# A change to a kernel

A Trainium2 kernel in raw Bass. Each change is traced through the code before it is run; then its result is given, and at the end why.

## The inputs

From the reference program:

~~~python
D_MODEL = 1024
BATCH = 1
SEQ = 1024
DEPTH = 1
MIX_WIDTH = D_MODEL // 2
HG_KEY_DIM = 128
HG_HEADS = MIX_WIDTH // HG_KEY_DIM
HG_VAL_DIM = MIX_WIDTH // HG_HEADS
HG_KEY_WIDTH = HG_HEADS * HG_KEY_DIM
HG_WIDTH = HG_HEADS * HG_VAL_DIM
HG_CHUNK = 64
DIFF_HEAD_DIM = 64
DIFF_HEADS = MIX_WIDTH // (2 * DIFF_HEAD_DIM)
DIFF_QK_WIDTH = DIFF_HEADS * 2 * DIFF_HEAD_DIM
DIFF_V_WIDTH = DIFF_HEADS * 2 * DIFF_HEAD_DIM
Q_BLOCK = 128
IN_WIDTH = 2 * HG_KEY_WIDTH + 2 * HG_WIDTH + 2 * DIFF_QK_WIDTH + 2 * DIFF_V_WIDTH + 2 * D_MODEL
RMS_EPS = 1e-6
kernel_name = "hybrid_hgrn2_diffattn_gated_block"
_drawn_inputs = setup_inputs
def setup_inputs(seed: int = 0) -> dict:
    key = jax.random.key(seed)
    ks = jax.random.split(key, 20)
    f32 = jnp.float32
    n = lambda k, shape, s: jax.random.normal(k, shape, f32) * s
    return {
        "x": n(ks[0], (BATCH, SEQ, D_MODEL), 1.0),
        "c": n(ks[1], (BATCH, D_MODEL), 1.0),
        "w_ada": n(ks[2], (DEPTH, D_MODEL, 3 * D_MODEL), D_MODEL ** -0.5),
        "b_ada": n(ks[3], (DEPTH, 3 * D_MODEL), 0.01),
        "g_pre": 1.0 + n(ks[4], (DEPTH, D_MODEL), 0.02),
        "g_post": 1.0 + n(ks[5], (DEPTH, D_MODEL), 0.02),
        "w_in": n(ks[6], (DEPTH, D_MODEL, IN_WIDTH), D_MODEL ** -0.5),
        "lb_logits": n(ks[7], (DEPTH + 1, HG_KEY_WIDTH), 0.5),
        "hg_norm_gain": 1.0 + n(ks[8], (DEPTH, HG_WIDTH), 0.02),
        "lambda_q1": n(ks[9], (DEPTH, DIFF_HEAD_DIM), 0.1),
        "lambda_k1": n(ks[10], (DEPTH, DIFF_HEAD_DIM), 0.1),
        "lambda_q2": n(ks[11], (DEPTH, DIFF_HEAD_DIM), 0.1),
        "lambda_k2": n(ks[12], (DEPTH, DIFF_HEAD_DIM), 0.1),
        "diff_norm_gain": 1.0 + n(ks[13], (DEPTH, DIFF_V_WIDTH), 0.02),
        "w_branch_a": n(ks[14], (DEPTH, HG_WIDTH, D_MODEL), HG_WIDTH ** -0.5),
        "w_branch_b": n(ks[15], (DEPTH, DIFF_V_WIDTH, D_MODEL), DIFF_V_WIDTH ** -0.5),
        "w_out": n(ks[16], (DEPTH, D_MODEL, D_MODEL), D_MODEL ** -0.5),
    }
def setup_inputs(seed=0):
    import zlib
    import numpy as np
    out = dict(_drawn_inputs(seed))
    spreads = {}
    factors = {'b_ada': 3.826,
     'g_pre': 3.243,
     'g_post': 13.595,
     'hg_norm_gain': 31.342,
     'lambda_q1': 27.691,
     'lambda_k1': 41.558,
     'lambda_k2': 37.352,
     'diff_norm_gain': 38.007,
     'lambda_q2': 8.0}
    for name, (base, spread) in spreads.items():
        noise = np.random.default_rng([zlib.crc32(name.encode()), seed]).standard_normal(out[name].shape)
        drawn = base * np.exp(spread * noise) if base else spread * noise
        out[name] = __import__('jax').numpy.asarray(drawn.astype(out[name].dtype))
    for name, factor in factors.items():
        out[name] = (out[name] * factor).astype(out[name].dtype)
    return out
~~~

## The kernel

This version passes the check below. Parts that the changes do not touch are left out, as marked.

~~~python
from contextlib import ExitStack
import numpy as np
import concourse.bass as bass
from concourse import mybir
ALU = mybir.AluOpType
ACT = mybir.ActivationFunctionType
AX_X = mybir.AxisListType.X
F32 = mybir.dt.float32
F32R = mybir.dt.float32r
I32 = mybir.dt.int32
P = 128
D = 1024
S = 1024
KT = D // P
NT = S // P
# ... lines 16 to 18 left out
LEVELS = [1, 2, 4, 8, 16, 32, 64]
# ... lines 20 to 40 left out
ADDED = (M2, M7, M3)
def tile_of(g, j):
    r, pair = divmod(g, 4)
    if r < HEADS:
        return PAIRS[pair][j], r
    return ("ma" if r == HEADS else "mb"), 2 * pair + j
def at_product(r, kind_pair, x):
    return PROD * (4 * r + kind_pair) + x
def use(n):
    return n - 6
def slot(v):
    return v % 4 if v < 8 else (v - 8) % 3
def ring_at(v):
    return v - 3 if v < 11 else v - 2
def high_on_act(g):
    return g >= 2
def act_highs(v):
    return v - use(2 * PROD)
def pool_highs(v):
    return v
def act_reads(n):
    return sum((m % PROD) in COPIED for m in range(n + 1))
def dve_reads(n):
    return sum((m % PROD) in ADDED for m in range(2 * PROD, n + 1))
SLOTS = 2 * STEPS
ROUND_SLOTS = 2 * ROUND
ROWS = [7, 6, 5, 4, 3, 2, 1, 0]
QK_AT = [2, 7, 12, 17, 22, 27, 32, 36]
EXP_AT = [4, 9, 14, 19, 24, 29, 34, 37]
COMB_AT = [6, 11, 16, 21, 26, 31, 35, 39]
TR_AT = [(8, 9), (13, 14), (18, 19), (23, 24), (28,), (33,), (37,), (41,)]
PV_AT = [11, 16, 21, 26, 30, 35, 39, 43]
DVT_AT = (0, 3)
SSB_AT = (34, 50)
# ... lines 75 to 81 stand in the diff
GATEA_0, MULA_0 = (30, 33), (31, 34)
SUM_HIGH_AT = {16: M6, 20: M5, 24: M7, 28: M4}
SUM_LOW_AT = {17: M6, 21: M5, 26: M7, 30: M4}
EVICT_AT = {19: (2, 0), 23: (2, 1), 27: (3, 0), 29: (3, 1)}
SECOND = [2, 3, 4, 7, 0, 1, 5, 6]
GATE_BUF = [0, 1, 0, 1, 0, 2, 0, 2]
GATE_SUM_AT = [4 * ROUND_SLOTS + e for e in (12, 13, 23, 24, 27, 30, 33, 38)]
GATE_AT = 4 * ROUND_SLOTS + 43
PIECES = [(0, 2), (2, 4), (4, 8)]
def units(m):
    out = []
    for h in range(HEADS):
        s = m - ROUND_SLOTS * (h + 1)
        for name, at in (("dvt", DVT_AT), ("ssb", SSB_AT)):
            out += [(name, h, z) for z in range(2) if s == at[z]]
        for p, i in enumerate(ROWS):
            if s == PV_AT[p]:
                out.append(("pv", h, i))
            if s == QK_AT[p]:
                out.append(("qk", h, i))
            out += [("tr", h, 2 * i + half) for half, at in enumerate(TR_AT[p]) if s == at]
    for h in range(HEADS):
        s = m - ROUND_SLOTS * h
        if s in LEV_AT:
            out.append(("lev", h, LEV_AT.index(s)))
        for name, at in (("vt", VT_AT), ("kt", KT_AT), ("st", ST_AT), ("o", O_AT), ("ssa", SSA_AT)):
            out += [(name, h, z) for z in range(2) if s == at[z]]
    return out
def attention(m, at):
    return [(h, z) for h in range(HEADS) for z in range(len(at)) if m == ROUND_SLOTS * (h + 1) + at[z]]
def recurrence(m, at, first=None):
    return [(h, z) for h in range(HEADS) for z in range(len(at))
            if m == ROUND_SLOTS * h + (first if first and h == 0 else at)[z]]
ORDER = [u for m in range(SLOTS) for u in units(m)]
# ... lines 116 to 123 left out
    return before(u, [k for k, e in BANK_Y.items() if e == "act"])
def y_dve(u):
    return before(u, [k for k, e in BANK_Y.items() if e == "dve"])
# ... lines 127 to 134 left out
def build(nc, x, c, w_ada, b_ada, g_pre, g_post, w_in, lb_logits, hg_norm_gain, lambda_q1, lambda_k1,
          lambda_q2, lambda_k2, diff_norm_gain, w_branch_a, w_branch_b, w_out, out):
    ctx = ExitStack()
    with ctx:
        BLOCK = 4096
        START = SCRATCH + 128
        def block_at(name, at, n=1, dt=F32, shape=None):
            return nc.alloc_sbuf_tensor_at(name, shape or [P, int(n * 1024)], dt, offset=START + int(at * BLOCK))
# ... lines 143 to 214 left out
        masks = [small(f"mask{n}", 64) for n in range(len(LEVELS) - 1)]
# ... lines 216 to 240 left out
        def sem(name):
            return ctx.enter_context(nc.semaphore(name))
# ... lines 243 to 253 left out
        s_rx = sem("s_rx")
        s_rsq = sem("s_rsq")
        s_xna, s_xnb = sem("s_xna"), sem("s_xnb")
        s_xtr = sem("s_xtr")
        s_xt = sem("s_xt")
        s_acc = sem("s_acc")
        s_modp = sem("s_modp")
        s_mod = sem("s_mod")
        s_lb = sem("s_lb")
        s_gain = sem("s_gain")
        s_dv = sem("s_dv")
        s_b, s_bh, s_bl = sem("s_b"), sem("s_bh"), sem("s_bl")
        s_t1, s_t2, s_t3, s_t4 = sem("s_t1"), sem("s_t2"), sem("s_t3"), sem("s_t4")
        s_bhi = [sem(f"s_bhi{m}") for m in range(PROD)]
        s_blo = [sem(f"s_blo{m}") for m in range(PROD)]
        s_wq = [[sem(f"s_wq{z}_{m}") for m in range(4)] for z in range(2)]
        s_whi = sem("s_whi")
        s_whj = sem("s_whj")
        s_wsum = sem("s_wsum")
        s_wlo = sem("s_wlo")
        s_first = sem("s_first")
        s_proj = sem("s_proj")
        s_pja = sem("s_pja")
        s_pjd = sem("s_pjd")
        s_fp = sem("s_fp")
        s_f = sem("s_f")
        s_gs = sem("s_gs")
        s_gm = sem("s_gm")
        s_ms = sem("s_ms")
        s_unit = {n: sem("s_u_" + n) for n in ("ssa", "pv", "tr", "ssb", "vt", "lev", "kt", "dvt", "st", "o", "br", "qk")}
        s_ya = sem("s_ya")
        s_yd = sem("s_yd")
        s_xa = sem("s_xa")
        s_max = sem("s_max")
# ... lines 288 to 294 stand in the diff
        s_rva, s_rvb = sem("s_rva"), sem("s_rvb")
        s_rta, s_rtb = sem("s_rta"), sem("s_rtb")
        s_oah = sem("s_oah")
        s_obh = sem("s_obh")
        s_kept = [sem(f"s_kept{b}") for b in "ab"]
        s_or = [sem(f"s_or{b}") for b in "ab"]
        s_ohi = [sem(f"s_ohi{b}") for b in "ab"]
        s_olo = [sem(f"s_olo{b}") for b in "ab"]
        s_wb = [sem(f"s_wb{z}") for z in range(2)]
        s_wbhi = sem("s_wbhi")
        s_wblo = sem("s_wblo")
        s_bro = sem("s_bro")
        s_ysum = sem("s_ysum")
        s_wo = [sem(f"s_wo{n}") for n in range(4)]
        s_agl = [sem(f"s_agl{n}") for n in range(3)]
        s_agd = sem("s_agd")
        s_gpr = sem("s_gpr")
        s_gps = sem("s_gps")
        s_gp = sem("s_gp")
        s_gb = sem("s_gb")
        s_y2s = sem("s_y2s")
        s_ro = sem("s_ro")
        s_rsqo = sem("s_rsqo")
        s_xr = [sem(f"s_xr{n}") for n in range(4)]
        s_fin = sem("s_fin")
        s_gps_o = sem("s_gps_o")
        s_dsum = sem("s_dsum")
        s_out = [sem(f"s_out{n}") for n in range(2)]
        w_in_v = w_in[0].rearrange("(k p) n -> p k n", p=P)
        x_v = x[0]
        out_v = out[0]
        nc_ok = nc.allow_non_contiguous_dma(reason="columns of small vectors")
        ctx.enter_context(nc_ok)
        block = ctx.enter_context(nc.Block())
# ... lines 329 to 359 left out
        def _(sp_):
# ... lines 361 to 401 left out
            for n, t in enumerate((lambda_q1, lambda_k1, lambda_q2, lambda_k2)):
                sp_.dma_start(lam_in[:, n, :], t.to_broadcast([P, 64])).then_inc(s_lam, 16)
# ... lines 404 to 477 left out
        def _(pool):
            def select(view, pattern, base, mult, fill, op=ALU.is_ge):
                pool.affine_select(out=view, in_=view, compare_op=op, fill=fill, base=base,
                                   pattern=pattern, channel_multiplier=mult).then_inc(s_const, 1)
# ... lines 482 to 489 left out
            for g, m in zip(LEVELS, masks):
                select(m[:, :].rearrange("p (b j) -> p b j", j=g), [[-2 * g, 64 // g], [0, g]], 0, 1, 0.0)
            pool.wait_ge(s_const, done[0])
            for g, m in zip(LEVELS, masks):
# ... lines 494 to 600 left out
        def _(pe):
            def unit(u):
# ... lines 603 to 643 left out
                        pe.wait_ge(s_pjd, dve_reads(at_product(h, 1 if name == "vt" else 2, M3 if n else M2)))
                    for kk in range(4):
                        cc = 4 * n + kk
                        last = pe.transpose(bx[:, kk * P:(kk + 1) * P], stage[:, cc * P:(cc + 1) * P], ident[:, :])
                elif name == "lev":
                    if n == 0:
                        pe.wait_ge(s_f, 2 * h + 2)
                        pe.wait_ge(s_pja, act_reads(at_product(h, 0, M4)))
                        if h:
                            pe.wait_ge(s_pjd, dve_reads(at_product(h, 0, M7)))
                    else:
                        pe.wait_ge(s_upd, 8 * h + n)
                    for cc in range(NT):
                        for z in range(2):
                            zs = slice(cc * P + 64 * z, cc * P + 64 * z + 64)
                            zp = slice(64 * z, 64 * z + 64)
                            if n == 0:
                                last = pe.matmul(by[zp, cc * 64:(cc + 1) * 64], k[:, zs], q[:, zs], start=True, stop=True)
                            elif n < 7:
                                qv = q[:, zs].rearrange("p (b s j) -> p b s j", s=2, j=LEVELS[n - 1])[:, :, 1, :]
                                last = pe.matmul(by[zp, cc * 32:(cc + 1) * 32], k[:, zs], qv, start=True, stop=True)
                            elif z == 0:
                                last = pe.matmul(by[zp, cc * 64:(cc + 1) * 64], k[:, zs],
                                                 q[:, cc * P + 64:(cc + 1) * P], start=True, stop=True)
                elif name == "kt":
                    pe.wait_ge(s_upd, 8 * h + 8)
                    for kk in range(4):
                        cc = 4 * n + kk
                        last = pe.transpose(by[:, kk * P:(kk + 1) * P], k[:, cc * P:(cc + 1) * P], ident[:, :])
                elif name == "st":
                    pe.wait_ge(s_ya, y_act(("kt", h, n)) + 1)
                    for cc in range(4 * n, min(4 * n + 4, NT - 1)):
                        cs = slice(cc * P, (cc + 1) * P)
# ... lines 677 to 682 stand in the diff
                        last = pe.matmul(dst, v_tok[:, cs], sc[:, cs], start=True, stop=(cc == 0))
                        if cc > 0:
                            last = pe.matmul(dst, st[:, (cc - 1) * P:cc * P], q[:, cs], start=False, stop=True)
                elif name == "ssa":
                    pe.wait_ge(s_sqa, 2 * h + n + 1)
                    last = pe.matmul(by[:, :], ones[:, :], k[:, n * HALF:(n + 1) * HALF], start=True, stop=True)
                elif name == "ssb":
                    pe.wait_ge(s_sqb, 2 * h + n + 1)
                    last = pe.matmul(bx[:, :], ones[:, :], (sig, p1)[n][:, 0:HALF], start=True, stop=True)
                last.then_inc(s_unit[name], 1)
            pe.wait_ge(s_const, N_IDENT)
            pe.wait_ge(s_small, 7 * 16)
            pe.transpose(mod_bank[:, 0:VECS], vec_rows[0:VECS, :], ident[0:VECS, 0:VECS]).then_inc(s_vect, 1)
            def x_block(n):
                half, kk = divmod(n, KT)
                if n == 0:
                    pe.wait_ge(s_xna, 4)
                elif n == KT:
                    pe.wait_ge(s_xnb, 4)
                if n == 7:
                    pe.wait_ge(s_xt, 1)
                elif n >= 8:
                    pe.wait_ge(s_xt, n - 3 if n < 11 else n - 2)
                for t in range(4):
                    last = pe.transpose(xt_bank[n][:, t * P:(t + 1) * P],
                                        x_in[:, (4 * half + t) * D + kk * P:(4 * half + t) * D + (kk + 1) * P], ident[:, :])
                last.then_inc(s_xtr, 1)
            def mod_columns(p):
                a, b = PIECES[p]
                pe.wait_ge(s_acc, KT * (p + 1))
                if p:
                    pe.wait_ge(s_mod, p)
                for z in range(2):
# ... lines 716 to 836 left out
            for n in range(4 * KT):
                branch(n)
                if n == 16:
                    pe.wait_ge(s_pja, act_reads(STEPS - 1))
                    pe.wait_ge(s_pjd, dve_reads(STEPS - 1))
                    for e in range(KT):
                        last = pe.matmul(pj[e // 4][:, (e % 4) * P:(e % 4 + 1) * P], gate_col[:, e:e + 1].to_broadcast([P, P]),
# ... lines 844 to 849 left out
        def _(act):
            row = 0
            for v in (c, b_ada, g_pre, g_post, hg_norm_gain, diff_norm_gain, lb_logits):
                rows = v.rearrange("a (k p) -> (a k) p", p=P)
                act.dma_start(vec_rows[row:row + rows.shape[0], :], rows).then_inc(s_small, 16)
                row += rows.shape[0]
# ... lines 856 to 953 left out
                    act.wait_ge(s_ysum, 2 * KT)
                    if t >= 2:
                        act.wait_ge(s_out[t % 2], 32 * (t // 2))
                    act.activation(part(rows_o[t % 2][1], 0), bank[:, :], ACT.Copy).then_inc(s_pja, 1)
                else:
                    name, e = tile_of(g, 1)
                    dst = home(g, 1, 0)
                    if name == "q":
                        act.wait_ge(s_unit["o"], 2 * r)
                    elif name == "hg" and r:
                        act.wait_ge(s_oah, 2 * r)
                    elif name == "dq" and r:
                        act.wait_ge(s_unit["qk"], 16 * r)
                    elif name == "dq":
                        act.wait_ge(s_bl, 16)
                    elif name == "dg" and r:
                        act.wait_ge(s_obh, 2 * r)
                    elif name == "dg":
                        act.wait_ge(s_t3, 1)
                    elif name == "ma":
                        y_free(act, e)
                    elif name == "mb":
                        act.wait_ge(s_obh, 2 * HEADS)
                    act.activation(dst, bank[:, :], ACT.Sigmoid if name == "mb" else ACT.Copy).then_inc(s_pja, 1)
            gates = [0]
            def gate_sig(gate, half):
                if gates[0]:
                    act.wait_ge(s_gm, gates[0])
                act.activation(sig[:, :], part(gate, half), ACT.Sigmoid).then_inc(s_gs, 1)
                gates[0] += 1
            def forget(r, half):
                if r:
                    act.wait_ge(s_unit["ssa"], 2 * r)
# ... lines 987 to 993 stand in the diff
                        act.wait_ge(s_proj, 5)
                    else:
                        act.wait_ge(s_first, 1)
                    act.activation(part(k, half), bank, ACT.Sigmoid, scale=-1.0).then_inc(s_fp, 1)
# ... lines 998 to 1003 stand in the diff
            def merge_gate(g, m, j, half):
                if m == M4:
                    act.wait_ge(s_pja, act_reads(PROD * g + m))
                else:
                    act.wait_ge(s_pjd, dve_reads(PROD * g + m))
                act.activation(home(g, j, half), home(g, j, half), ACT.Sigmoid).then_inc(s_ms, 1)
            def weight_high(n):
                g, m = divmod(n, PROD)
                a11, a12, a21, a22 = w_raw[g % 2]
                v = use(n)
                act.wait_ge(s_proj, ring_at(v))
                sums = 5 * (g - 2)
                if m == M1:
                    act.wait_ge(s_wq[g % 2][0], 16 * (g // 2 + 1))
                elif m == M2:
                    act.wait_ge(s_wq[g % 2][1], 16 * (g // 2 + 1))
                elif m == M4:
                    act.wait_ge(s_wq[g % 2][3], 16 * (g // 2 + 1))
                else:
                    act.wait_ge(s_wsum, sums + {M6: 3, M5: 4, M7: 1, M3: 5}[m])
                raw = {M1: a11, M2: a12, M6: w_sum[slot(v)], M5: a11, M7: a21, M3: a12, M4: a22}[m]
                act.activation(w_hi[slot(v)][:, :], raw[:, :], ACT.Copy).then_inc(s_whj, 1)
            def exps(h, i):
                w = (i + 1) * P
                no = row_no(h, i)
                act.wait_ge(s_max, no + 1)
                act.activation(nm[:, 2 * (i % 2):2 * (i % 2) + 2], mx[:, 0:2], ACT.Copy, scale=-0.125).then_inc(s_nm, 1)
                act.wait_ge(s_nm, no + 1)
                for m in range(2):
                    if m == 0 and no >= 2:
                        act.wait_ge(s_unit["tr"], tr_count(no - 1))
                    if m == 1 and no > 0:
                        act.wait_ge(s_comb, no)
# ... lines 1037 to 1052 left out
                    act.activation(ob[:, n * P:(n + 1) * P], by[:, 0:P], ACT.Copy).then_inc(s_ya, 1)
                elif name == "vt":
                    act.wait_ge(s_unit["vt"], 2 * h + n + 1)
                    act.activation(part(v_tok, n), bx[:, :], ACT.Copy).then_inc(s_xa, 1)
                elif name == "dvt":
                    act.wait_ge(s_unit["dvt"], 2 * h + n + 1)
                    if h == 0:
                        act.wait_ge(s_t3, 1)
                    act.activation(part(va_tok, n), bx[:, :], ACT.Copy).then_inc(s_xa, 1)
                elif name == "kt":
                    act.wait_ge(s_unit["kt"], 2 * h + n + 1)
                    act.activation(part(kt, n), by[:, :], ACT.Copy).then_inc(s_ya, 1)
                elif name == "o":
                    act.wait_ge(s_unit["o"], 2 * h + n + 1)
                    if n == 0 and h:
                        act.wait_ge(s_kept[0], 16 * h)
                    act.activation(part(oa, n), by[:, :], ACT.Copy).then_inc(s_ya, 1)
                elif name == "ssa":
                    act.wait_ge(s_unit["ssa"], 2 * h + n + 1)
                    act.activation(part(rms, n), by[:, :], ACT.Copy, scale=UP * RS / P, bias=EPS * RS).then_inc(s_ya, 1)
                elif name == "ssb":
                    act.wait_ge(s_unit["ssb"], 2 * h + n + 1)
                    if n:
                        act.wait_ge(s_obh, 2 * h + 1)
                    act.activation(sig[:, :], bx[:, :], ACT.Copy, scale=UP * RS / P, bias=EPS * RS).then_inc(s_xa, 1)
            def o_high(b):
                act.wait_ge(s_or[b], 16 * HEADS)
                act.wait_ge(s_proj, use(STEPS - PROD + (M2 if b == 0 else M7)) + 1)
                for h in range(HEADS):
                    act.activation(o_hi[b][:, h * S:(h + 1) * S], o_raw[b][h][:, :], ACT.Copy).then_inc(s_ohi[b], 1)
            def wb_high(m):
                z = m % 2
                act.wait_ge(s_wb[z], 16 * (m // 2 + 1))
                if m >= 2:
# ... lines 1087 to 1094 stand in the diff
                for h, e in attention(m, ROOTB_AT):
                    act.wait_ge(s_rvb, 2 * h + e + 1)
                    act.activation(sig[:, :], sig[:, :], ACT.Sqrt).then_inc(s_rtb, 1)
                if m in EVICT_AT:
                    first_out(*EVICT_AT[m])
                if z == 0 and n > 2 * PROD:
                    event(n - 1)
                if z == 0 and 2 * PROD <= n + 2 < STEPS and high_on_act((n + 2) // PROD):
                    weight_high(n + 2)
                if m < SLOTS:
                    for u in units(m):
                        unit(u)
                for h, e in recurrence(m, GATEA_AT, GATEA_0):
                    if h == 0:
                        act.wait_ge(s_pja, 8)
                        gate_sig(gate_a, 1 - e)
                    elif e == 0:
                        act.wait_ge(s_pjd, dve_reads(at_product(h, 1, M7)))
                        gate_sig(gate_a, 1)
                    else:
                        act.wait_ge(s_pja, act_reads(at_product(h, 1, M4)))
                        gate_sig(gate_a, 0)
                for h, e in attention(m, GATEB_AT):
                    if h and e == 0:
                        act.wait_ge(s_obh, 2 * h)
                    if e == 0:
                        act.wait_ge(s_pjd, dve_reads(at_product(h, 3, M7)))
                        gate_sig(gate_b, 1)
                    else:
                        act.wait_ge(s_pja, act_reads(at_product(h, 3, M4)))
# ... lines 1125 to 1130 stand in the diff
                        merge_gate(g - 1, p, j, half)
                if z == 1 and x in (1, 2, 3, 4) and 4 * (HEADS + 1) <= g < GROUPS:
                    merge_gate(g - 4, *((M2, 0, 0), (M4, 1, 0), (M7, 1, 1), (M3, 0, 1))[x - 1])
                for h, p in attention(m, EXP_AT):
                    exps(h, ROWS[p])
                for h, e in recurrence(m, SQA_AT):
                    act.wait_ge(s_clipa, 2 * h + e + 1)
                    act.activation(part(k, e), part(k, e), ACT.Square, scale=DOWN).then_inc(s_sqa, 1)
                for h, e in recurrence(m, ROOTA_AT):
                    act.wait_ge(s_rva, 2 * h + e + 1)
                    act.activation(part(rms, e), part(rms, e), ACT.Sqrt).then_inc(s_rta, 1)
                for h, e in attention(m, SQB_AT):
                    act.wait_ge(s_clipb, 2 * h + e + 1)
                    t = (sig, p1)[e][:, 0:HALF]
                    act.activation(t, t, ACT.Square, scale=DOWN).then_inc(s_sqb, 1)
                if m in SUM_HIGH_AT:
                    e = SUM_HIGH_AT[m]
                    if e == M6:
                        act.wait_ge(s_t2, 4)
                    elif e == M5:
                        act.wait_ge(s_t1, 4)
                    elif e == M7:
                        act.wait_ge(s_t3, 1)
                    else:
                        act.wait_ge(s_t4, 1)
                    sum_high(e, b_raw[e])
                if m == 59:
                    act.wait_ge(s_lamd, 1)
                    act.activation(lam_exp, lam_sum, ACT.Exp).then_inc(s_lame, 1)
                if m == 2 * (STEPS - PROD + M2 + 3):
                    o_high(0)
                if m == 2 * (STEPS - PROD + M7 + 2):
                    o_high(1)
                if m in (SLOTS - 10, SLOTS - 8):
# ... lines 1165 to 1210 left out
            def square_o(k, src, dst):
                if k:
                    act.wait_ge(s_y2s, k)
                act.activation(sq_o[:, 0:src.shape[-1]], src, ACT.Square, accum_out=dst).then_inc(s_y2s, 1)
# ... lines 1215 to 1245 left out
        def _(dve):
            seq = [0]
            def then(ins):
                seq[0] += 1
                ins.then_inc(s_dv, 1)
                dve.wait_ge(s_dv, seq[0])
# ... lines 1252 to 1256 left out
            then(dve.tensor_tensor(c_silu, c_col, c_sig, ALU.mult))
            dve.tensor_scalar(gain_a, gain_a, RS_HALF, None, ALU.mult)
            dve.tensor_scalar(gain_b, gain_b, (1.0 - LAM_INIT) * RS_HALF, None, ALU.mult).then_inc(s_gain, 1)
            def norm(half):
                dve.wait_ge(s_ssx, 4 * half + 4)
                ts = slice(4 * half, 4 * half + 4)
                then(dve.tensor_scalar(ss_x[:, ts], ss_x[:, ts], RS / D, EPS * RS, ALU.mult, ALU.add))
                dve.reciprocal(r_x[:, ts], ss_x[:, ts]).then_inc(s_rx, 1)
            def scale_x(t):
                x_t = x_in[:, t * D:(t + 1) * D]
                dve.tensor_scalar(x_t, x_t, r_x[:, t:t + 1], None, ALU.mult).then_inc(s_xna, 1)
            def add_ada(p, kk):
# ... lines 1269 to 1272 left out
                if kk == 0:
                    dve.tensor_scalar(part_acc, ada[p][kk][:, :], c_silu[:, 0:1], None, ALU.mult).then_inc(s_acc, 1)
                else:
                    dve.wait_ge(s_acc, KT * p + kk)
                    dve.scalar_tensor_tensor(out=part_acc, in0=ada[p][kk][:, :], scalar=c_silu[:, kk:kk + 1], in1=part_acc,
                                             op0=ALU.mult, op1=ALU.add).then_inc(s_acc, 1)
            def mod_piece(p):
# ... lines 1280 to 1282 left out
                then(dve.tensor_tensor(mod_both[:, :, a:b], psum[:, :, a:b], b_both[:, :, a:b], ALU.add))
                dve.scalar_tensor_tensor(out=mod_s[:, a:b], in0=mod_1[:, a:b], scalar=1.0, in1=pre_col[:, a:b], op0=ALU.add,
                                         op1=ALU.mult).then_inc(s_mod, 1)
# ... lines 1286 to 1360 left out
                if name == "f":
                    dve.wait_ge(s_unit["st"], 2 * r)
                elif name == "q":
                    dve.wait_ge(s_unit["o"], 2 * r)
                elif name == "i" and r:
                    dve.wait_ge(s_unit["dvt"], 2 * r)
                elif name == "i":
                    dve.wait_ge(s_blo[M6], 1)
                elif name == "dv":
                    dve.wait_ge(s_unit["vt"], 2 * (r + 1))
                elif name == "dq" and r:
                    dve.wait_ge(s_unit["qk"], 16 * (r - 1) + 8)
                elif name == "dk" and r:
                    dve.wait_ge(s_unit["qk"], 16 * r)
                elif name in ("dq", "dk"):
                    dve.wait_ge(s_bl, 16)
                elif name == "hg" and r:
                    dve.wait_ge(s_oah, 2 * r)
                elif name == "dg" and r:
                    dve.wait_ge(s_obh, 2 * (r - 1) + 1)
                elif name == "dg":
                    dve.wait_ge(s_t3, 1)
                elif name == "ma":
                    y_free(dve, e)
                elif name == "mb":
                    dve.wait_ge(s_obh, 2 * HEADS)
                dve.wait_ge(s_proj, use(n) + 1)
                dve.wait_ge(s_pja, act_reads({M2: n - 1, M7: n - 1, M3: n - 3}[m]))
                dve.tensor_tensor(home(g, j, half), pj[n % 2][:, :], snap[:, :], ALU.add).then_inc(s_pjd, 1)
            gates = [0]
            def gate_mul(gate, half):
                gates[0] += 1
                dve.wait_ge(s_gs, gates[0])
# ... lines 1394 to 1406 stand in the diff
                    i, w = n, (n + 1) * P
                    no = row_no(h, i)
                    dve.wait_ge(s_unit["qk"], 2 * no + 2)
                    diag = sp[:, :, i * P:(i + 1) * P]
                    both = causal[:, :].rearrange("p (a t) -> p a t", a=1).to_broadcast([P, 2, P])
                    then(dve.tensor_tensor(diag, diag, both, ALU.add))
                    dve.reduce_max(mx[:, 0:2], sp[:, :, 0:w], AX_X).then_inc(s_max, 1)
                elif name == "lev":
                    dve.wait_ge(s_unit["lev"], 8 * h + n + 1)
                    if n == 0:
                        if h:
                            dve.wait_ge(s_unit["o"], 2 * h)
                        for z in range(2):
                            zp = slice(64 * z, 64 * z + 64)
                            dst = sc[zp, :].rearrange("p (c t) -> p c t", c=NT)[:, :, 64 * z:64 * z + 64]
                            src = by[zp, :].rearrange("p (c t) -> p c t", c=NT)
                            eye = ident[zp, 64 * z:64 * z + 64].rearrange("p (a t) -> p a t", a=1)
                            ins = dve.tensor_tensor(dst, src, eye.to_broadcast([64, NT, 64]), ALU.mult)
                        ins.then_inc(s_yd, 1)
# ... lines 1426 to 1431 stand in the diff
                        if g == 64:
                            dst = sc[0:64, :].rearrange("p (c s j) -> p c s j", c=NT, s=2)[:, :, 1, :]
                            ins = dve.tensor_copy(dst, by[0:64, :].rearrange("p (c j) -> p c j", c=NT))
                        else:
                            for z in range(2):
                                zp = slice(64 * z, 64 * z + 64)
                                dst = sc[zp, :].rearrange("p (c y b s j) -> p c y b s j", c=NT, y=2, s=2, j=g)[:, :, z, :, 1, :]
                                mask = masks[n - 1][zp, 32 * z:32 * z + 32].bitcast(I32).rearrange("p (a b j) -> p a b j", a=1, j=g)
# ... lines 1440 to 1449 stand in the diff
                        dve.wait_ge(s_upd, 8 * h + 8)
                    else:
                        dve.wait_ge(s_yd, y_dve(("st", h, 0)) + 1)
                    for cc in range(4 * n, min(4 * n + 4, NT - 1)):
                        dst, src = st[:, cc * P:(cc + 1) * P], by[:, (cc % 4) * P:(cc % 4 + 1) * P]
                        if cc == 0:
                            ins = dve.tensor_copy(dst, src)
                        else:
                            ins = dve.scalar_tensor_tensor(out=dst, in0=st[:, (cc - 1) * P:cc * P], scalar=f128_[:, cc:cc + 1],
                                                           in1=src, op0=ALU.mult, op1=ALU.add)
                        if cc == min(4 * n + 3, NT - 2):
                            ins.then_inc(s_yd, 1)
                        else:
                            then(ins)
            def clip_a(h, n):
                dve.wait_ge(s_ya, y_act(("o", h, n)) + 1)
                dve.tensor_scalar(part(k, n), part(oa, n), BIG, -BIG, ALU.min, ALU.max).then_inc(s_clipa, 1)
            def clip_b(h, e):
                dve.wait_ge(s_ya, y_act(("pv", h, 0 if e else 4)) + 1)
                if e == 0:
                    dve.wait_ge(s_gm, gates[0])
                if e == 0 and h:
                    dve.wait_ge(s_obh, 2 * h)
                dve.tensor_scalar((sig, p1)[e][:, 0:HALF], part(ob, 1 - e), BIG, -BIG, ALU.min, ALU.max).then_inc(s_clipb, 1)
            def over(buf, done):
                then(dve.reciprocal(buf, buf))
                dve.scalar_tensor_tensor(out=buf, in0=buf, scalar=OVER, in1=buf, op0=ALU.is_gt, op1=ALU.mult).then_inc(done, 1)
            def combine(h, i):
                w, pair = (i + 1) * P, 2 * (i % 2)
                dve.wait_ge(s_exp, 2 * row_no(h, i) + 2)
                then(dve.reciprocal(rden[:, 0:2], den[:, pair:pair + 2]))
                then(dve.tensor_scalar(p1[:, 0:w], p1[:, 0:w], rden[:, 1:2], neg_lam, ALU.mult, ALU.mult))
                dve.scalar_tensor_tensor(out=p0[i % 2][:, 0:w], in0=p0[i % 2][:, 0:w], scalar=rden[:, 0:1], in1=p1[:, 0:w],
                                         op0=ALU.mult, op1=ALU.add).then_inc(s_comb, 1)
            def finish(o, root, gain, gate, done):
                then(dve.tensor_tensor(o, o, root, ALU.mult))
                dve.scalar_tensor_tensor(out=o, in0=o, scalar=gain, in1=gate, op0=ALU.mult, op1=ALU.mult).then_inc(done, 1)
            def o_low(b):
                for h in range(HEADS):
                    dve.wait_ge(s_ohi[b], h + 1)
                    if h == 0:
                        dve.wait_ge(s_proj, use(STEPS - PROD + (M6 if b == 0 else M3)) + 1)
                    cut = slice(h * S, (h + 1) * S)
                    dve.tensor_tensor(o_lo[b][:, cut], o_raw[b][h][:, :], o_hi[b][:, cut].bitcast(F32),
                                      ALU.subtract).then_inc(s_olo[b], 1)
            for m in range(2 * PROD, SLOTS + 2):
# ... lines 1496 to 1501 stand in the diff
                    finish(part(ob, half), sig[:, :], gain_b[:, h:h + 1], part(gate_b, half), s_obh)
                for h, p in attention(m, COMB_AT):
                    combine(h, ROWS[p])
                for h, e in recurrence(m, MULA_AT, MULA_0):
                    gate_mul(gate_a, 1 - e)
                for h, e in attention(m, MULB_AT):
                    gate_mul(gate_b, 1 - e)
                if m < SLOTS:
                    for u in units(m):
                        unit(u)
                for h, e in recurrence(m, CLIPA_AT):
                    clip_a(h, e)
                for h, e in recurrence(m, OVERA_AT):
                    dve.wait_ge(s_ya, y_act(("ssa", h, e)) + 1)
                    over(part(rms, e), s_rva)
                for h, e in recurrence(m, FINA_AT):
                    dve.wait_ge(s_rta, 2 * h + e + 1)
                    finish(part(oa, e), part(rms, e), gain_a[:, h:h + 1], part(gate_a, e), s_oah)
                for h, e in attention(m, CLIPB_AT):
                    clip_b(h, e)
                for h, e in attention(m, OVERB_AT):
                    dve.wait_ge(s_xa, x_act(("ssb", h, e)) + 1)
                    over(sig[:, :], s_rvb)
                if m in GATE_SUM_AT:
                    kk = GATE_SUM_AT.index(m)
                    z = GATE_BUF[kk]
                    dve.wait_ge(s_agl[z], 16 * GATE_BUF[:kk + 1].count(z))
                    if kk == 0:
                        dve.wait_ge(s_unit["o"], 2 * HEADS)
                    if kk == 0:
                        dve.tensor_scalar(acc_g[:, :], ada_g[0][:, :], c_silu[:, 0:1], None, ALU.mult).then_inc(s_agd, 1)
                    else:
                        dve.wait_ge(s_agd, kk)
                        dve.scalar_tensor_tensor(out=acc_g[:, :], in0=ada_g[z][:, :], scalar=c_silu[:, kk:kk + 1],
                                                 in1=acc_g[:, :], op0=ALU.mult, op1=ALU.add).then_inc(s_agd, 1)
                if m in SUM_LOW_AT:
                    sum_low(SUM_LOW_AT[m], b_raw[SUM_LOW_AT[m]])
                if m == 47:
                    dve.wait_ge(s_lam, 64)
                    then(dve.tensor_tensor(lam_in[:, 0, :], lam_in[:, 0, :], lam_in[:, 1, :], ALU.mult))
                    then(dve.tensor_tensor(lam_in[:, 2, :], lam_in[:, 2, :], lam_in[:, 3, :], ALU.mult))
                    dve.reduce_sum(lam_sum[:, 0:1], lam_in[:, 0, :], AX_X)
                    dve.reduce_sum(lam_sum[:, 1:2], lam_in[:, 2, :], AX_X).then_inc(s_lamd, 1)
                if m == 61:
                    dve.wait_ge(s_lame, 1)
                    then(dve.tensor_tensor(neg_lam, lam_exp[:, 1:2], lam_exp[:, 0:1], ALU.subtract))
                    then(dve.tensor_scalar(neg_lam, neg_lam, -LAM_INIT, None, ALU.add))
                if m == GATE_AT + 1:
                    dve.wait_ge(s_gps, 1)
                    then(dve.tensor_tensor(gate_col, bx[:, 0:KT], b_gate, ALU.add))
                    dve.tensor_tensor(gate_col, gate_col, post_col, ALU.mult).then_inc(s_gp, 1)
# ... lines 1553 to 1562 left out
            for n in range(4 * KT):
# ... lines 1564 to 1574 left out
                if b == 0:
                    dve.tensor_tensor(part(y[m], half), bank[:, :], part(y[m], half), ALU.mult).then_inc(s_bro, 1)
                else:
                    dve.tensor_tensor(part(sb[m], half), bank[:, :], part(sb[m], half), ALU.mult).then_inc(s_bro, 1)
# ... lines 1579 to 1625 left out
            def norm_o(i):
                dve.wait_ge(s_y2s, i + 1 if i < NT - 2 else NT)
                then(dve.tensor_scalar(ss_o[:, i:i + 1], ss_o[:, i:i + 1], RS / D, EPS * RS, ALU.mult, ALU.add))
                dve.reciprocal(r_o[:, i:i + 1], ss_o[:, i:i + 1]).then_inc(s_ro, 1)
            def scale_o(i):
# ... lines 1631 to 1633 left out
                dve.tensor_tensor(scaled[j][:, :], rows_o[t % 2][j][:, :], gp_row[:, :], ALU.mult).then_inc(s_gps_o, 1)
            def finish_o(i):
# ... lines 1636 to 1639 left out
                dve.scalar_tensor_tensor(out=rows_o[t % 2][j][:, :], in0=scaled[j][:, :], scalar=r_o[:, i:i + 1],
                                         in1=res[i % 4][:, :], op0=ALU.mult, op1=ALU.add).then_inc(s_fin, 1)
# ... lines 1642 to 1648 left out
            for n in range(STEPS + 1, END):
# ... lines 1650 to 1661 left out
                if t == PAIRS_OUT - 1 and x == PROD - 2:
                    dve.wait_ge(s_pjd, dve_reads(n - 1))
                    dve.tensor_tensor(part(scaled[1], 1), part(last, 1), part(gp_row, 1), ALU.mult).then_inc(s_gps_o, 1)
                if x == PROD - 1:
                    dve.wait_ge(s_pjd, dve_reads(n - 1))
                    scale_o(2 * t)
                    if t == PAIRS_OUT - 1:
                        dve.wait_ge(s_y2s, NT - 1)
                        then(dve.tensor_scalar(part_o, ss_o[:, NT - 1:NT], RS / D, EPS * RS, ALU.mult, ALU.add))
# ... lines 1671 to 1675 left out
            then(dve.scalar_tensor_tensor(out=ss_o[:, NT - 1:NT], in0=t_o, scalar=RS / D, in1=part_o, op0=ALU.mult, op1=ALU.add))
            dve.reciprocal(r_o[:, NT - 1:NT], ss_o[:, NT - 1:NT]).then_inc(s_ro, 1)
            dve.tensor_tensor(part(scaled[1], 0), pj[(END - 1) % 2][:, :], part(gp_row, 0), ALU.mult).then_inc(s_gps_o, 1)
# ... lines 1679 to 1681 left out
            for half in (1, 0):
                dve.scalar_tensor_tensor(out=part(last, half), in0=part(scaled[1], half), scalar=r_o[:, NT - 1:NT],
                                         in1=part(res[3], half), op0=ALU.mult, op1=ALU.add).then_inc(s_fin, 1)
_INS = ["x", "c", "w_ada", "b_ada", "g_pre", "g_post", "w_in", "lb_logits", "hg_norm_gain", "lambda_q1", "lambda_k1",
        "lambda_q2", "lambda_k2", "diff_norm_gain", "w_branch_a", "w_branch_b", "w_out"]
def kernel(**inputs):
# ... lines 1688 to 1691 left out
    for name in _INS:
        a = np.ascontiguousarray(inputs[name])
        arrays[f"in_{name}"] = a
        args.append(nc.dram_tensor(f"in_{name}", a.shape, mybir.dt.from_np(a.dtype), kind="ExternalInput").ap())
    out = nc.dram_tensor("out_x", inputs["x"].shape, F32, kind="ExternalOutput").ap()
# ... lines 1697 to 1699 left out
~~~

## The check

Each version is built for the chip and then run in the instruction-level simulator with its race detector on. The run must end, and the outputs must be finite and agree with the reference within bounds. A version can fail by a data race, a semaphore race, a deadlock, NaN or inf, wrong values, a read of memory that it has not written, or a refusal by the build. The simulator fills memory that was never written with NaN and refuses most reads of bytes that still belong to an earlier tile.

## Change 1, to the kernel above

~~~diff
--- before.py
+++ after.py
@@ -75,7 +75,9 @@
 CLIPB_AT, SQB_AT, OVERB_AT, ROOTB_AT, FINB_AT = (30, 46), (31, 47), (42, 51), (45, 53), (47, 54)
 GATEB_AT, MULB_AT = (10, 13), (11, 14)
 F_AT = (10, 12)
+F_SCALE_AT = (10, 15)
 LEV_AT = [18, 23, 28, 32, 37, 41, 45, 48]
+PAIR_AT = [s + 1 for s in LEV_AT[1:]]
 VT_AT, KT_AT, ST_AT, O_AT, SSA_AT = (21, 26), (50, 51), (53, 54), (56, 57), (61, 63)
 CLIPA_AT, SQA_AT, OVERA_AT, ROOTA_AT, FINA_AT = (58, 59), (59, 60), (63, 70), (73, 73), (75, 76)
 GATEA_AT, MULA_AT = (25, 28), (26, 29)
@@ -288,7 +290,7 @@
         s_nm = sem("s_nm")
         s_exp = sem("s_exp")
         s_comb = sem("s_comb")
-        s_upd = sem("s_upd")
+        s_upd, s_upq = sem("s_upd"), sem("s_upq")
         s_sqb = sem("s_sqb")
         s_clipa, s_clipb = sem("s_clipa"), sem("s_clipb")
         s_sqa = sem("s_sqa")
@@ -677,6 +679,7 @@
                         last = pe.matmul(by[:, (cc % 4) * P:(cc % 4 + 1) * P], kt[:, cs], v_tok[:, cs], start=True, stop=True)
                 elif name == "o":
                     pe.wait_ge(s_yd, y_dve(("st", h, 1)) + 1)
+                    pe.wait_ge(s_upq, len(LEVELS) * (h + 1))
                     for cc in range(4 * n, 4 * n + 4):
                         cs = slice(cc * P, (cc + 1) * P)
                         dst = by[:, (cc % 4) * P:(cc % 4 + 1) * P]
@@ -987,7 +990,6 @@
                     act.wait_ge(s_pjd, dve_reads(at_product(r, 0, M3 if half else M2)))
                     act.activation(part(k, half), part(f, half), ACT.Sigmoid, scale=-1.0).then_inc(s_fp, 1)
                     act.activation(part(f, half), part(f, half), ACT.Sigmoid).then_inc(s_fp, 1)
-                    act.wait_ge(s_fp, 4 * r + 2 * half)
                 else:
                     bank = first_banks[0][half]
                     if half:
@@ -998,6 +1000,9 @@
                     act.activation(part(f, half), bank, ACT.Sigmoid).then_inc(s_pja, 1)
                     act.wait_ge(s_fp, half + 1)
                     act.wait_ge(s_pja, 2 * half + 1)
+            def forget_scale(r, half):
+                if r:
+                    act.wait_ge(s_fp, 4 * r + 2 * half)
                 act.activation(part(k, half), part(k, half), ACT.Copy, scale=one_less_lb[:, r:r + 1])
                 act.activation(part(f, half), part(f, half), ACT.Identity, scale=one_less_lb[:, r:r + 1],
                                bias=lb[:, r:r + 1]).then_inc(s_f, 1)
@@ -1087,8 +1092,10 @@
                     act.wait_ge(s_unit["br"], 2 * (m - 1))
                 act.activation(wb_hi[z][:, :], wb_raw[z][:, :], ACT.Copy).then_inc(s_wbhi, 1)
             forget(0, 0)
+            forget_scale(0, 0)
             first_out(1, 0)
             forget(0, 1)
+            forget_scale(0, 1)
             first_out(1, 1)
             for m in range(2 * PROD, SLOTS + 2):
                 n, z = divmod(m, 2)
@@ -1125,6 +1132,8 @@
                         gate_sig(gate_b, 0)
                 for h, e in recurrence(m, F_AT):
                     forget(h, e)
+                for h, e in recurrence(m, F_SCALE_AT):
+                    forget_scale(h, e)
                 g, x = divmod(n, PROD)
                 if z == 1 and x == 0 and g > 4 * (HEADS + 1):
                     for p, j, half in ((M2, 0, 0), (M7, 1, 1), (M3, 0, 1)):
@@ -1394,13 +1403,17 @@
                 dve.tensor_tensor(part(gate, half), part(gate, half), sig[:, :], ALU.mult).then_inc(s_gm, 1)
             fs = {1: f[:, :], 2: f2[:, :], 4: f[:, 0:256], 8: f[:, 256:384], 16: f[:, 384:448], 32: f[:, 448:480],
                   64: f64_, 128: f128_}
-            def update(g):
+            def update_q(g):
                 pairs = fs[g].rearrange("p (b s) -> p b s", s=2)
                 qv = q[:, :].rearrange("p (b s j) -> p b s j", s=2, j=g)[:, :, 1, :]
+                dve.tensor_tensor(qv, qv, pairs[:, :, 0:1].to_broadcast([P, 512 // g, g]), ALU.mult).then_inc(s_upq, 1)
+            def update_k(g):
+                pairs = fs[g].rearrange("p (b s) -> p b s", s=2)
                 kv = k[:, :].rearrange("p (b s j) -> p b s j", s=2, j=g)[:, :, 0, :]
-                shape = [P, 512 // g, g]
-                dve.tensor_tensor(qv, qv, pairs[:, :, 0:1].to_broadcast(shape), ALU.mult)
-                dve.tensor_tensor(kv, kv, pairs[:, :, 1:2].to_broadcast(shape), ALU.mult).then_inc(s_upd, 1)
+                dve.tensor_tensor(kv, kv, pairs[:, :, 1:2].to_broadcast([P, 512 // g, g]), ALU.mult).then_inc(s_upd, 1)
+            def pair_up(g):
+                pairs = fs[g].rearrange("p (b s) -> p b s", s=2)
+                then(dve.tensor_tensor(fs[2 * g], pairs[:, :, 0], pairs[:, :, 1], ALU.mult))
             def unit(u):
                 name, h, n = u
                 if name == "qk":
@@ -1426,6 +1439,9 @@
                         dve.tensor_tensor(q[:, :], q[:, :], f[:, :], ALU.mult).then_inc(s_upd, 1)
                     else:
                         g = LEVELS[n - 1]
+                        if n == NT - 1:
+                            dve.wait_ge(s_upd, 8 * h + n)
+                            update_k(g)
                         dve.wait_ge(s_yd, y_dve(u))
                         if g == 1 and h:
                             dve.wait_ge(s_oah, 2 * h)
@@ -1440,10 +1456,12 @@
                                 src = by[zp, 0:NT * 32].rearrange("p (c b j) -> p c b j", c=NT, j=g)
                                 ins = dve.copy_predicated(dst, mask.to_broadcast([64, NT, 32 // g, g]), src)
                         ins.then_inc(s_yd, 1)
-                        dve.wait_ge(s_upd, 8 * h + n)
-                        update(g)
-                        pairs = fs[g].rearrange("p (b s) -> p b s", s=2)
-                        then(dve.tensor_tensor(fs[2 * g], pairs[:, :, 0], pairs[:, :, 1], ALU.mult))
+                        if n == NT - 1:
+                            update_q(g)
+                        else:
+                            dve.wait_ge(s_upd, 8 * h + n)
+                            update_q(g)
+                            update_k(g)
                 elif name == "st":
                     dve.wait_ge(s_unit["st"], 2 * h + n + 1)
                     if n == 0:
@@ -1496,6 +1514,8 @@
                 n, z = divmod(m, 2)
                 if z == 0 and n > 2 * PROD:
                     event(n - 1)
+                for h, e in recurrence(m, PAIR_AT):
+                    pair_up(LEVELS[e])
                 for h, e in attention(m, FINB_AT):
                     dve.wait_ge(s_rtb, 2 * h + e + 1)
                     half = 1 - e
~~~

### Trace

1. The hunks, in order.
 - Schedule constants: adds `F_SCALE_AT = (10, 15)` and `PAIR_AT`, which is `LEV_AT[1:]` plus one: 24, 29, 33, 38, 42, 46, 49.
 - Semaphores: adds `s_upq`.
 - PE unit "o": adds a wait for `s_upq` at `7*(h+1)`.
 - ACT `forget`: its last two activations (`k` scaled, `f` scaled with bias, increment of `s_f`) move into `forget_scale`. The `s_fp` wait for r > 0 moves with them.
 - ACT prologue: calls `forget_scale(0, 0)` and `forget_scale(0, 1)`.
 - ACT slot loop: adds `recurrence(m, F_SCALE_AT)`, calling `forget_scale(h, e)`.
 - DVE: `update` is split into `update_q` (increments `s_upq`) and `update_k` (increments `s_upd`); the product into `fs[2 * g]`, which stood in unit "lev" after `update(g)`, becomes `pair_up`.
 - DVE unit "lev": at n = 7, `update_k` runs before the `sc` copy and `update_q` after it. Other levels keep q then k.
 - DVE slot loop: adds `pair_up(LEVELS[e])` at `PAIR_AT`.

2. `s_upq` count. Levels n = 1 to 7 each run `update_q` once, so there are 7 increments per head and 28 over four heads. The "o" unit waits for 7 at h = 0, 14 at h = 1, 28 at h = 3. Only one engine increments it. No deadlock: `update_q(64)` is issued in slot 48 of the head and "o" comes at 56. Closed by `pe.wait_ge(s_upq, len(LEVELS) * (h + 1))`.

3. `s_upd` count. Level 0 increments once (`q*f`) and levels 1 to 7 once each, making 8 per head. At n = 7, h = 0 the new wait `dve.wait_ge(s_upd, 8 * h + n)` needs 7, which are levels 0 to 6. `update_k(64)` brings 8, which "kt" needs.
 Could `update_k(64)` overwrite `k` while PE level 7 still reads it? The "lev" branch opens with `dve.wait_ge(s_unit["lev"], 8 * h + n + 1)`, so PE has finished that level. The same wait covers the later write of `q`. Closed.

4. Does PE level n+1 see the new `q` when it waits only on `s_upd`? `update_q` is issued before `update_k` on the same engine, and the increment sits on the later instruction. The VectorE queue is strict FIFO by the Trainium skill's TensorE page, and the old `update` had that same shape. At n = 7 the order is reversed, and that is where "o" gets its own `s_upq` wait. Closed.

5. `pair_up` timing. For h = 0, `pair_up(1)` runs at m = 24, after level 1 at 23 and before level 2 at 28; it writes `f2` and waits through `then`. `pair_up(2)` at 29 reads `f2` and writes `f[:, 0:256]`; the readers of `f` at level 1 are DVE instructions covered by the `s_upd` wait of level 2. `pair_up(32)` at 46 fills `f64_` before level 7 at 48. `pair_up(64)` at 49 fills `f128_` before "st" at 53. Level 7's `update_k` reads `f64_`, already waited for. Closed.

6. `forget` for r >= 1. `s_fp` receives one increment per half at r = 0 (two in all), then two per half. At r = 1, half 0 the two activations bring it to 4, and `forget_scale(1, 0)` waits for `4*1 + 0 = 4`. Half 1 brings 6 and waits for 6. The slots are in order: `forget(1, 1)` at offset 12, its scaling at 15. The "lev" unit comes at 18. Closed.

7. `forget` for r = 0. The prologue runs `forget(0, half)` and then `forget_scale(0, half)` at once, which is the old order. After it `s_f` is 2. `s_pja` has 1 from half 0 of `f`, and 3 after half 1 of `f` by `act.wait_ge(s_pja, 2 * half + 1)`, so one increment comes from each `first_out`; it stands at 4 after the prologue.

8. Does the slot loop also match h = 0? The loop is `for m in range(2 * PROD, SLOTS + 2)`. The definition of `PROD` is left out, but M1 to M7 are the seven products and `divmod(n, PROD)` yields them, so `2 * PROD` is 14.
 `recurrence(m, at)` yields every h from 0 with `m == ROUND_SLOTS * h + at[z]`. With `F_AT = (10, 12)` the h = 0 entries are slots 10 and 12, below 14 and never met. With `F_SCALE_AT` the entry (0, 0) is slot 10, not met, but (0, 1) is slot 15, which is in the range. No `first` argument is passed, so `forget_scale(0, 1)` runs a second time at m = 15.

9. Effect of that second call. It has r = 0, so `if r:` skips the only wait. It reads and rewrites `part(k, 1)` and `part(f, 1)` in place: `k` is multiplied by `one_less_lb` twice, and `f` becomes `lb + (1-lb)*(lb + (1-lb)*sigmoid)`. `s_f` goes to 3.

10. Is the second write of `k` ordered with the PE read? PE level 0 of head 0 waits `s_f >= 2`, met already by the prologue. Its other wait is `act_reads(at_product(0, 0, M4))`. `ADDED` is M2, M7, M3; taking `COPIED` as the remaining four products, that count is at most 4, and `s_pja` is 4 after the prologue. `if h:` skips the third. So none of these waits reaches past slot 15 of ACT: PE may run `pe.matmul(by[...], k[:, zs], ...)` on columns of half 1 while ACT rewrites them. PE's own slot position does not bind ACT, since the engines run independently.

11. DVE's `q*f` at level 0 waits on `s_unit["lev"]`, which follows PE and not ACT's second pass, so that wait does not order its read of `f` half 1. On ACT itself, the second call reads `k` and `f` that the first call wrote, with no wait on `s_f` between. The skill's VectorE page warns that same-engine read after write without a semaphore can be stale, and the kernel waits before such reads elsewhere.

12. Later heads. `s_f` is one too high. At h = 1, PE waits for 4, which is met after `forget_scale(1, 0)` (3 + 1) at slot 66, before `forget_scale(1, 1)` at 71. The read of half 1 of `k` is then not ordered by `s_f` for this and later heads.

13. No change of shape, space or operand legality arises: the activations and tensor operations are the old ones. Nothing hangs: each added or moved wait counts increments placed ahead of it in the slot order, and the repeated call only raises `s_f`.

14. Weighing. The repeated `forget_scale(0, 1)` is certain. It damages values on every schedule (a wrong `f` and `k` for half of head 0), which a comparison would show at the end. The unordered accesses of `k` and `f` come in the first slots and the race detector is on, so a data race is met first, ahead of wrong values. A semaphore race on `s_f` is less likely, since only ACT increments it. The forecast is a failure by data race.

Verdict before the run: it fails with a data race (chance of passing: 3 in 100).

### Result

The version failed with a data race.

~~~text
RaceCondition: Single-core race (core 0)
READ(k_123) without proper synchronization with prior op WRITE(k_123) which is Activation instruction #80, but this READ is only synchronized with Activation instructions through #79.
Prior Instruction I-6869 : ACT Activation wait:S[s_pja]>=3 out=[dt.float32@k_123_set+512:[[1024, 128], [1, 512]]] in=[dt.float32@k_123_set+512:[[1024, 128], [1, 512]], 0, dt.float32@cols_198_set+120:[[256, 128], [1, 1]], 0] func=ActivationFunctionType.Copy 
Current Instruction I-6873 : ACT Activation out=[dt.float32@k_123_set+512:[[1024, 128], [1, 512]]] in=[dt.float32@k_123_set+512:[[1024, 128], [1, 512]], 0, dt.float32@cols_198_set+120:[[256, 128], [1, 1]], 0] func=ActivationFunctionType.Copy 
~~~

## Trying a fix

Steps 8 and 11 found this. I-6869 is the prologue's scaling of half 1 of `k`; I-6873 is its repeat from (0, 1) of `F_SCALE_AT`, synchronized only through #79, not #80. The slot loop must skip head 0; a wait would leave the double scaling.

~~~diff
--- before.py
+++ after.py
@@ -1134,5 +1134,6 @@
                     forget(h, e)
                 for h, e in recurrence(m, F_SCALE_AT):
-                    forget_scale(h, e)
+                    if h:
+                        forget_scale(h, e)
                 g, x = divmod(n, PROD)
                 if z == 1 and x == 0 and g > 4 * (HEADS + 1):
~~~

Head 0 is scaled only by the prologue, so `s_f` ends it at 2 and each later head adds 2, matching `2 * h + 2` on PE. The `s_fp` waits for later heads count 4, 6, 8 and onward as before. `update_q(64)` is covered by `s_upq`, and `pair_up` runs before its readers. The remaining risk is a fault hidden so far, such as left-out storage shared with `f2` that the later `pair_up` would touch. Chance of passing: 90 in 100.

The patched version passed the check.

The run confirms that the repeated call was the fault and that none it hid fails the check; the patched version was not run on a chip. The patch cures it and gives up nothing: head 0 keeps the scaling of its prologue, and later heads keep slots 10 and 15. Passing `F_AT` as `first` to `recurrence` would also skip head 0, if `PROD` is 7. The forecast's worry about storage shared with `f2` was a guess at left-out lines.

## Why change 1 failed

By the message's rule, an ACT read after an ACT write needs a wait that covers the write or an explicit drain; issue order does not count. Before the change the scaling stood inside `forget`, called from the loop only at `F_AT = (10, 12)`; for head 0 those slots lie below the loop's start if `PROD` is 7, so head 0 was scaled once.

A chip would be harmed too: the code scales `k` and `f` of half 1 twice on any schedule. Whether this particular read would be stale on silicon was not run.

The trace in hindsight. The forecast was right. Step 8 decided it: `forget_scale(0, 1)` "runs a second time at m = 15". Step 11 names the reported pair.

Some steps rest on left-out lines: step 7 on the body of `first_out`, step 8 on the value of `PROD`, step 10 on `COPIED` and on PE's left-out lines, where an earlier wait for a later ACT instruction would order its read, step 11 on `sum_low`, which DVE calls at slot 17, before level 0, and which may wait for the `sum_high` that ACT issues at slot 16, after the second call, and step 12 on `ROUND` (slots 66 and 71). The message settles the repeated call. It does not test the PE, DVE and later-head cases of steps 10 to 12, which were not reported; the patched version lacks the extra call behind them.

To carry over. When a helper is split and one part gets its own slot table, check each table entry for the first head against the loop's start, because a prologue call may rely on the old offsets falling below it.
